# A change to a kernel

A Trainium2 kernel in Tile for eight cores. Each change is traced through the code before it is run; then its result is given, and at the end why.

## The inputs

From the reference program:

~~~python
D_MODEL = 1024
BATCH = 1
SEQ = 1024
DEPTH = 2
GRID_W = 64
CTX_LEN = 256
HEAD_DIM = 64
Q_BLOCK = 128
WINDOW = 128
ROPE_THETA = 10000.0
RMS_EPS = 1e-6
GN_EPS = 64e-5
N_EVEN = (DEPTH + 1) // 2
N_ODD = DEPTH // 2
A_HEADS = D_MODEL // (2 * HEAD_DIM)
A_KV_HEADS = A_HEADS // 4
B_HEADS = D_MODEL // (2 * HEAD_DIM)
B_LORA = 64
A_WIDTH = A_HEADS * HEAD_DIM
A_KV_WIDTH = A_KV_HEADS * HEAD_DIM
B_WIDTH = B_HEADS * HEAD_DIM
B_PROJ = 3 * B_WIDTH + 4 * B_LORA
EVEN_IN = A_WIDTH + 2 * A_KV_WIDTH + B_PROJ + A_WIDTH + B_WIDTH
EVEN_MIX = A_WIDTH + B_WIDTH
C_HEADS = D_MODEL // HEAD_DIM
C_KV_HEADS = C_HEADS // 4
C_WIDTH = C_HEADS * HEAD_DIM
C_KV_WIDTH = C_KV_HEADS * HEAD_DIM
ODD_IN = C_WIDTH + 2 * C_KV_WIDTH + C_WIDTH
kernel_name = 'hybrid_dit_gqa_rwkv7_swa_prefix'
_drawn_inputs = setup_float32
def setup_float32(seed: int = 0) -> dict:
    key = jax.random.key(0)
    ks = jax.random.split(key, 27)
    f32 = jnp.float32
    D = D_MODEL
    def nrm(k, shape, s):
        return jax.random.normal(k, shape, f32) * s
    return {
        'x': nrm(ks[0], (BATCH, SEQ, D), 1.0),
        'c': nrm(ks[1], (BATCH, D), 1.0),
        'ctx': nrm(ks[2], (BATCH, CTX_LEN, D), 1.0),
        'c_ctx': nrm(ks[3], (D,), 1.0),
        'w_mod': nrm(ks[4], (DEPTH, D, 3 * D), 0.5 * D ** -0.5),
        'b_mod': nrm(ks[5], (DEPTH, 3 * D), 0.01),
        'g_pre': 1.0 + nrm(ks[6], (DEPTH, D), 0.05),
        'g_post': 1.0 + nrm(ks[7], (DEPTH, D), 0.05),
        'w_in_even': nrm(ks[8], (N_EVEN, D, EVEN_IN), D ** -0.5),
        'w_out_even': nrm(ks[9], (N_EVEN, EVEN_MIX, D), EVEN_MIX ** -0.5),
        'qn_a': 1.0 + nrm(ks[10], (N_EVEN, HEAD_DIM), 0.05),
        'kn_a': 1.0 + nrm(ks[11], (N_EVEN, HEAD_DIM), 0.05),
        'mu_b': jax.random.uniform(ks[12], (N_EVEN, B_PROJ), f32, 0.1, 0.9),
        'w0_b': nrm(ks[13], (N_EVEN, 2, B_WIDTH), 0.5),
        'w2_b': nrm(ks[14], (N_EVEN, 2, B_LORA, B_WIDTH), B_LORA ** -0.5),
        'a0_b': nrm(ks[15], (N_EVEN, 2, B_WIDTH), 0.5),
        'a2_b': nrm(ks[16], (N_EVEN, 2, B_LORA, B_WIDTH), B_LORA ** -0.5),
        'kk_b': 0.85 + nrm(ks[17], (N_EVEN, B_WIDTH), 0.05),
        'ka_b': 1.0 + nrm(ks[18], (N_EVEN, B_WIDTH), 0.05),
        'rk_b': nrm(ks[19], (N_EVEN, B_HEADS, HEAD_DIM), 0.1),
        'gn_w_b': 1.0 + nrm(ks[20], (N_EVEN, B_WIDTH), 0.05),
        'gn_b_b': nrm(ks[21], (N_EVEN, B_WIDTH), 0.01),
        'w_in_odd': nrm(ks[22], (N_ODD, D, ODD_IN), D ** -0.5),
        'w_out_odd': nrm(ks[23], (N_ODD, C_WIDTH, D), C_WIDTH ** -0.5),
        'qn_c': 1.0 + nrm(ks[24], (N_ODD, HEAD_DIM), 0.05),
        'kn_c': 1.0 + nrm(ks[25], (N_ODD, HEAD_DIM), 0.05),
        'sink_c': nrm(ks[26], (N_ODD, C_HEADS), 0.5),
    }
def setup_float32(seed=0):
    import zlib
    import numpy as np
    out = dict(_drawn_inputs(seed))
    spreads = {}
    factors = {'g_post': 2.842,
     'qn_a': 8.0,
     'kn_a': 8.0,
     'kk_b': 6.764,
     'ka_b': 2.721,
     'gn_w_b': 4.337,
     'gn_b_b': 8.0,
     'qn_c': 8.0,
     'kn_c': 8.0,
     'sink_c': 8.0}
    for name, (base, spread) in spreads.items():
        noise = np.random.default_rng([zlib.crc32(name.encode()), seed]).standard_normal(out[name].shape)
        drawn = base * np.exp(spread * noise) if base else spread * noise
        out[name] = __import__('jax').numpy.asarray(drawn.astype(out[name].dtype))
    for name, factor in factors.items():
        out[name] = (out[name] * factor).astype(out[name].dtype)
    return out
def setup_inputs():
    return {k: jnp.asarray(v).astype(jnp.bfloat16) for k, v in setup_float32(0).items()}
~~~

## The kernel

This version passes the check below. Parts that the changes do not touch are left out, as marked.

~~~python
from contextlib import ExitStack
import numpy as np
import concourse.bass as bass
from concourse import mybir
from concourse.libnrt import PhysicalAddress, get_dma_mask_from_physical, logical_to_physical_core_id
F32 = mybir.dt.float32
F16 = mybir.dt.float16
BF = mybir.dt.bfloat16
FR = mybir.dt.float32r
AF = mybir.ActivationFunctionType
ALU = mybir.AluOpType
AX = mybir.AxisListType
GROUPS = [list(range(8))]
ALL8 = ("core_a", "core_b", "hbm")
DECAY = float(np.exp(-0.5))
NCH = 20
LT = {
    "xt": ((128, 1024), BF, 0, 10), "ct": ((128, 256), BF, 0, 10),
    "wmod0": ((128, 8, 384), BF, 0, 0), "wmod1": ((128, 8, 384), BF, 5, 9),
    "wq": ((128, 8, 768), BF, 0, 3), "wz": ((128, 8, 256), BF, 0, 1),
    "wh": ((128, 8, 3, 128), BF, 0, 2), "ex": ((128, 8, 8, 128), F16, 0, 2), "ec": ((128, 8, 8, 32), F16, 0, 2), "h0": ((128, 8, 160), F16, 0, 3),
    "w2": ((128, 2, 128), BF, 0, 4), "gq": ((128, 3, 64), F32, 0, 3),
# ... lines 23 to 29 left out
    "rd": ((128, 1280), F16, 4, 4), "kd": ((128, 1280), F16, 4, 4), "kkf": ((128, 2, 512), F16, 4, 4),
    "sqk": ((64, 1, 512), BF, 4, 4), "kk": ((128, 2, 512), F16, 4, 4), "km": ((128, 1280), F16, 4, 4),
    "bb": ((128, 2, 512), F16, 4, 4), "Pd": ((128, 2, 512), F32, 4, 4),
    "Pi": ((128, 2, 512), F32, 4, 4), "ka16": ((128, 2, 512), F16, 4, 4), "Pe": ((128, 2, 512), F16, 4, 4),
    "Pp": ((128, 2, 512), F32, 4, 4),
    "be": ((128, 2, 512), F16, 4, 4), "ke": ((128, 2, 512), F16, 4, 4), "prod": ((128, 1280), F16, 4, 4),
    "kr": ((128, NCH, 128), FR, 4, 6), "bdb": ((128, NCH, 128), FR, 0, 5), "bdk": ((128, NCH, 128), FR, 0, 5),
    "dg": ((128, NCH, 2, 64), F16, 0, 6), "bv": ((64, 1280), F16, 4, 8),
    "Vt": ((128, NCH, 64), F16, 4, 8), "KB": ((128, NCH, 128), F16, 4, 6), "bT": ((128, NCH, 64), F16, 4, 6),
    "kT": ((128, NCH, 64), F16, 4, 6), "AE": ((128, NCH, 128), F16, 4, 8), "BD": ((128, NCH, 128), F16, 4, 8),
    "Xn": ((128, NCH, 128), F16, 4, 8), "MN": ((128, NCH, 128), F16, 4, 7), "GT": ((128, NCH, 64), F16, 4, 8),
    "St": ((128, NCH, 64), F16, 4, 8), "ob": ((128, NCH, 64), F16, 6, 8), "mix": ((128, 1280), F16, 6, 10),
    "qa": ((128, 1280), F16, 0, 9), "ka": ((128, 1280), F16, 0, 9), "va": ((128, 10, 66), F16, 0, 9),
    "vct": ((64, 256), F16, 0, 9), "pt": ((128, 10, 512), F16, 2, 9),
# ... lines 44 to 52 left out
    "pt1b": ((128, 5, 512), F16, 12, 12), "mix1": ((128, 16, 64), F16, 12, 13), "mT1": ((128, 8, 128), F16, 13, 13),
    "eo": ((128, 8, 1024), BF, 13, 14), "mk": ((128, 4, 128), BF, 5, 12),
    "junk0": ((128, 1024), BF, 0, 0), "xh0": ((128, 1024), F16, 0, 0), "chh0": ((128, 256), F16, 0, 0),
    "xT0": ((128, 8, 128), F16, 0, 0), "xTc": ((128, 8, 32), F16, 0, 0), "wx": ((128, 2, 8, 3, 128), F16, 0, 2),
    "junk1": ((128, 1024), BF, 11, 11), "xh1": ((128, 1024), F16, 11, 11), "chh1": ((128, 256), F16, 11, 11),
    "xT1": ((128, 8, 160), F16, 11, 11),
    "qrawa": ((128, 10, 64), F16, 3, 3), "qt2a": ((128, 10, 64), F16, 3, 3), "qsqa": ((128, 10, 64), F32, 3, 3),
    "qrawk": ((128, 4, 64), F16, 11, 11), "qt2k": ((128, 4, 64), F16, 11, 11), "qsqk": ((128, 4, 64), F32, 11, 11),
    "qrawq": ((128, 16, 64), F16, 11, 11), "qt2q": ((128, 16, 64), F16, 11, 11), "qsqq": ((128, 16, 64), F32, 11, 11),
    "ci": ((128, 8, 64), F32, 4, 4),
    "junk2": ((128, 1024), BF, 10, 13),
}
def _masks():
    import ml_dtypes
    i = np.arange(128)
    m = np.zeros((8, 128, 4, 128), np.float32)
    left = np.where(i[None] >= i[:, None], 0.0, -1e30)
    right = np.where(i[None] <= i[:, None], 0.0, -1e30)
    for c in range(8):
        lf = left if c > 0 else np.full((128, 128), -1e30)
        rt = right if c < 7 else np.full((128, 128), -1e30)
        m[c, :, 0], m[c, :, 1], m[c, :, 2], m[c, :, 3] = lf, rt, lf.T, rt.T
    return m.astype(ml_dtypes.bfloat16)
def _layout(lt):
    size = {}
    for n, (sh, dt, a, b) in lt.items():
        e = 4 if dt in (F32, FR) else 2
        size[n] = (int(np.prod(sh[1:])) * e + 31) // 32 * 32
    placed, off = [], {}
    for n in sorted(lt, key=lambda k: -size[k]):
        a, b = lt[n][2:]
        busy = sorted((o, o + z) for o, z, c, d in placed if not (b < c or d < a))
        o = 0
        for lo, hi in busy:
            if o + size[n] <= lo:
                break
            o = max(o, hi)
        off[n] = o
        placed.append((o, size[n], a, b))
    return off, max(o + z for o, z, _, _ in placed)
def input_shard_spec():
    return {
# ... lines 95 to 108 left out
def _tables():
# ... lines 110 to 118 left out
    p = np.arange(128)
    i64 = np.arange(64)
    c16 = {}
    c16["ident"] = np.eye(128)
    c16["istackh"] = 0.5 * (p[:, None] % 64 == i64[None])
    c16["istack"] = (p[:, None] % 64 == i64[None]).astype(np.float32)
    j = p % 64
    fwd = (p < 64)[:, None]
    strict = np.where(fwd, j[:, None] < i64[None], j[:, None] > i64[None])
    incl = np.where(fwd, j[:, None] <= i64[None], j[:, None] >= i64[None])
    c16["mgram"] = np.concatenate([strict, incl], 1).astype(np.float32)
    for m in (2, 4, 8, 16, 32):
        same = (j[:, None] // (2 * m)) == (i64[None] // (2 * m))
        rb = (j[:, None] // m) % 2
        cb = (i64[None] // m) % 2
        low = np.where(fwd, (rb == 1) & (cb == 0), (rb == 0) & (cb == 1))
        c16["lv%d" % m] = -(same & low).astype(np.float32)
    same = (j[:, None] // 2) == (i64[None] // 2)
    c16["lv1"] = -(same & strict).astype(np.float32)
    c16["selr"] = ((p[:, None] < 64) & (p[:, None] % 64 == p[None] % 64)).astype(np.float32)
    c16["selk"] = ((p[:, None] >= 64) & (p[:, None] % 64 == p[None] % 64)).astype(np.float32)
    c16["half"] = np.full((128, 64), 0.5)
    off, parts, o = {}, [], 0
    for k, v in c16.items():
        off[k] = (o, v.shape[1])
        o += v.shape[1]
        parts.append(v)
    return rope, np.concatenate(parts, 1).astype(np.float16), off
def kernel(tc, ins, outs):
    nc = tc.nc
    V, S, G, T, SY = nc.vector, nc.scalar, nc.gpsimd, nc.tensor, nc.sync
    rope_np, c16_np, off = _tables()
    HALF = (slice(0, 64), slice(64, 128))
    def coll(pairs):
        outs_ = [o for o, _, _ in pairs]
        with tc.collective(replica_groups=GROUPS, shared_outs=outs_, sems=1) as cc:
            n = 0
            for o, i, kw in pairs:
                cc.remote_dma_broadcast_einops(o, i, remote_sem=cc.sems[0], **kw)
                n += 16
            cc.wait_inc(cc.sems[0], n, acquire=outs_)
    with (
        tc.sbuf_pool(name="cst", bufs=1) as cp,
        tc.sbuf_pool(name="big", bufs=1) as bp,
        tc.sbuf_pool(name="wk", bufs=2) as wk,
        tc.psum_pool(name="psA", bufs=2) as psA,
        tc.psum_pool(name="psB", bufs=3) as psB,
        tc.psum_pool(name="psC", bufs=1) as psC,
    ):
        def pa(shape, dt=F32):
            return psA.tile(shape, dt, name="pa", tag="pa")
        def pb(shape, dt=F32):
            return psB.tile(shape, dt, name="pb", tag="pb")
        def ps(shape, dt=F32):
            return psC.tile(shape, dt, name="ps", tag="ps", bufs=2)
        def pin(ins):
            return tc.keep_in_program_order(ins)
        def act(out, in_, f=AF.Copy, **kw):
            return S.activation(out, in_, f, **kw)
        loff, ltot = _layout(LT)
        tiles = {}
        def M(n):
            if n not in tiles:
                sh, dt = LT[n][:2]
                tiles[n] = bp.tile(list(sh), dt, name=n, offset=loff[n])
            return tiles[n]
        va1 = cp.tile([38, 128], BF, name="va1")
        vb1 = cp.tile([48, 128], BF, name="vb1")
        xt, ct, wmod0 = M("xt"), M("ct"), M("wmod0")
        ident = cp.tile([128, 128], F16, name="ident")
        I16 = ident[:]
        jm = cp.tile([128, 128], F32, name="jm")
        jn = (np.arange(128)[:, None] % 32 == np.arange(128)[None] % 32).astype(np.float32)
        c16 = cp.tile([128, c16_np.shape[1]], F16, name="c16")
        rope = cp.tile([128, 128], F32, name="rope")
        W = ins["w_in_even"][0]
        wq, wz, wh = M("wq"), M("wz"), M("wh")
        def wl(dst, src, eng=SY):
            eng.dma_start(out=dst, in_=src.rearrange("(k p) f -> p k f", p=128))
        SY.dma_start(out=xt[:], in_=ins["x"][0])
        S.dma_start(out=va1[0:8, :], in_=ins["c"].rearrange("o (k p) -> (o k) p", p=128))
# ... lines 200 to 202 left out
        S.dma_start(out=ident[:], in_=nc.inline_tensor(np.eye(128, dtype=np.float16), name="identt")[:, :])
        G.dma_start(out=jm[:], in_=nc.inline_tensor(jn, name="jmt")[:, :])
        G.dma_start(out=va1[16:32, :], in_=ins["g_pre"].rearrange("l (k p) -> (l k) p", p=128))
        G.dma_start(out=va1[32:38, :], in_=ins["b_mod"].rearrange("l (k p) -> (l k) p", p=128))
# ... lines 207 to 209 left out
        def C(k, a=0, b=None):
            o, n = off[k]
            return c16[:, o + a:o + (n if b is None else b)]
        neghalf = cp.tile([128, 16], F32, name="neghalf")
        V.memset(neghalf[:], -0.5)
        wpow = cp.tile([128, 1], F32, name="wpow")
# ... lines 216 to 220 left out
        zf = cp.tile([128, 64], F32, name="zf")
        V.memset(zf[:], 0.0)
        V.memset(gq[:], 1.0)
        def bdzero(t):
            for lo in (0, 64):
                pin(G.tensor_copy(t[lo:lo + 64, :, 64 - lo:128 - lo], zf[lo:lo + 64, :].unsqueeze(1).to_broadcast((64, NCH, 64))))
# ... lines 227 to 229 left out
        bdzero(bdb)
        def rsqrt(dst, src, n, lo=0, hi=128):
            G.tensor_tensor(dst, src, neghalf[lo:hi, 0:n], op=ALU.pow)
        va16 = cp.tile([38, 128], F16, name="va16")
# ... lines 234 to 236 left out
        vA = cp.tile([128, 38], F32, name="vA")
        V.tensor_copy(vA[:], pv[:])
        sc = cp.tile([128, 16], F32, name="sc")
        act(sc[:], vA[:, 0:16], AF.Tanh, scale=0.5)
        V.tensor_scalar(sc[:], sc[:], 0.5, 0.5, op0=ALU.mult, op1=ALU.add)
        cs = cp.tile([128, 8, 2], F16, name="cs")
        V.tensor_tensor(cs[:].rearrange("p k s -> p s k"), sc[:].rearrange("p (s k) -> p s k", s=2), vA[:, 0:16].rearrange("p (s k) -> p s k", s=2), op=ALU.mult)
        gs = cp.tile([128, 2, 2, 8], F32, name="gs")
        mo = cp.tile([128, 2, 2, 24], F32, name="mo")
        def mod_mm(l, wm):
            pm = pa([128, 3, 2])
            for b in range(3):
                for k in range(8):
                    T.matmul(pm[:, b, :], wm[:, k, 128 * b:128 * b + 128], cs[:, k, :], start=(k == 0), stop=(k == 7))
            my = cp.tile([128, 3, 2], F32, name="mymod%d" % l)
            V.tensor_tensor(my[:], pm[:], vA[:, 32 + 3 * l:35 + 3 * l].unsqueeze(2).to_broadcast((128, 3, 2)), op=ALU.add)
            return my
        def mod_ag(l, my):
            mod = cp.tile([128, 8, 6], F32, name="mod%d" % l)
            coll([(mod[:], my[:].rearrange("p b s -> p (b s)"), dict(repeat="R p f -> S p R f"))])
            V.tensor_copy(mo[:, l].rearrange("p s (r b) -> p r b s", b=3), mod[:].rearrange("p r (b s) -> p r b s", s=2))
            V.scalar_tensor_tensor(gs[:, l], mo[:, l, :, 8:16], 1.0, vA[:, 16 + 8 * l:24 + 8 * l].unsqueeze(1).to_broadcast((128, 2, 8)), op0=ALU.add, op1=ALU.mult)
            return mod
        def norm_rs(src_x, src_c, l):
            st = wk.tile([128, 4], F32, name="nst", tag="nst")
            junk = M("junk%d" % l)
            act(junk[:], src_x, AF.Square, accum_out=st[:, 0:1])
            act(junk[:, 0:256], src_c, AF.Square, accum_out=st[:, 2:3])
            pj = ps([128, 1])
            T.matmul(pj[:], jm[:], st[:, 2:3], start=True, stop=True)
            V.tensor_copy(st[:, 1:2], pj[:])
            V.tensor_scalar(st[:, 0:2], st[:, 0:2], 1.0 / 1024, 1e-6, op0=ALU.mult, op1=ALU.add)
            rs = wk.tile([128, 2], F32, name="nrs", tag="nrs")
            rsqrt(rs[:], st[:, 0:2], 2)
            return rs
# ... lines 272 to 289 left out
        def modulate(xc, l):
            h, (x, c) = M("h%d" % l), xc
            for k in range(8):
                V.tensor_scalar(h[:, k, 0:128], x[:, k, :], gs[:, l, 0, k:k + 1], mo[:, l, 0, k:k + 1], op0=ALU.mult, op1=ALU.add)
            hc = h[:, :, 128:160]
            V.tensor_tensor(hc, c[:, :, :], gs[:, l, 1, :].unsqueeze(2).to_broadcast((128, 8, 32)), op=ALU.mult)
            V.tensor_tensor(hc, hc, mo[:, l, 1, 0:8].unsqueeze(2).to_broadcast((128, 8, 32)), op=ALU.add)
            return h
# ... lines 298 to 301 left out
        for slot, half, base in ((0, 0, 768), (0, 1, 1280), (1, 0, 1792), (1, 1, 3072), (2, 0, 2560)):
# ... lines 303 to 325 left out
        wx, mo16 = M("wx"), cp.tile([128, 8, 2], F16, name="mo16")
# ... lines 327 to 333 left out
        hb = cp.tile([128, 3, 2], F32, name="hb")
        phb = pa([128, 3, 2])
        for slot in range(3):
# ... lines 337 to 339 left out
        for row, nm in ((0, "kk_b"), (1, "ka_b"), (2, "gn_w_b"), (3, "gn_b_b")):
# ... lines 341 to 353 left out
        qkn = cp.tile([128, 4, 64], BF, name="qkn")
# ... lines 355 to 357 left out
        e4 = cp.tile([128, 4, 128], F16, name="e4")
# ... lines 359 to 362 left out
        snkb = cp.tile([128, 16], BF, name="snkb")
        SY.dma_start(out=snkb[:], in_=bass.AP(ins["sink_c"], 0, [[0, 128], [1, 16]]))
        wl(wq[:], W[:, 0:768])
        vb16 = cp.tile([48, 128], F16, name="vb16")
# ... lines 367 to 369 left out
        vB = cp.tile([128, 48], F32, name="vB")
        V.tensor_copy(vB[:], pv2[:])
        V.tensor_copy(vB[64:128, 0:5], vB[0:64, 0:5])
        snk = cp.tile([128, 16], F32, name="snk")
        pin(V.tensor_copy(snk[:], snkb[:]))
        gn = cp.tile([128, 4, 64], F32, name="gn")
        pin(V.tensor_copy(gn[:].rearrange("p g (e i) -> p g i e", e=2), qkn[:].rearrange("p g (i e) -> p g i e", e=2)))
        ct_ = cp.tile([128, 4, 2, 64], F16, name="ct_")
# ... lines 378 to 383 left out
        V.tensor_copy(gq[96:128, 0], gn[96:128, 1, :])
        def dei(ap):
            return ap.rearrange("p (h i e) -> p h e i", i=32, e=2)
        def qknorm(pq, nh, gains, out, name):
# ... lines 388 to 393 left out
            ss = wk.tile([128, nh], F32, name="qss", tag="qss" + name)
            V.tensor_reduce(ss[:], sq[:], axis=AX.X, op=ALU.add)
            V.tensor_scalar(ss[:], ss[:], 1.0 / 64, 1e-6, op0=ALU.mult, op1=ALU.add)
            rs = wk.tile([128, nh], F32, name="qrs", tag="qrs" + name)
# ... lines 398 to 412 left out
        SEG = ((0, 512, 1), (512, 512, 513), (1024, 256, 1027))
        def heads_mm(slot, i):
            p = ps([128, 512])
            for k in range(8):
                if i < 2:
                    T.matmul(p[:], wx[:, 0, k, slot, :], ex[:, 4 * i:4 * i + 4, k, :], start=(k == 0), stop=(k == 7))
                else:
                    T.matmul(p[:, 0:256], wx[:, 1, k, slot, :], ec[:, :, k, :], start=(k == 0), stop=(k == 7))
            return p
        mut = cp.tile([128, 4, 2], F32, name="mut")
        for j in range(4):
            V.tensor_scalar(mut[:, j, 0:1], vB[:, 7 + j:8 + j], -1.0, 1.0, op0=ALU.mult, op1=ALU.add)
            V.tensor_scalar(mut[:, j, 1:2], vB[:, 7 + j:8 + j], 0.5, None, op0=ALU.mult)
        mixw = M("mixw")
        for j, (src, col, parts, n) in enumerate(((C("selr"), 0, 128, 128), (C("selk"), 0, 128, 128), (I16, 1, 64, 64), (I16, 2, 128, 128), (w2[:, 1, :], 3, 128, 128))):
            for e in range(2):
                V.tensor_scalar(mixw[0:parts, 2 * j + e, 0:n], src[0:parts, 0:n], mut[0:parts, col, e:e + 1], None, op0=ALU.mult)
        def mixmm(p, j, pad, po, n, parts=128, m=128):
            T.matmul(p, mixw[0:parts, 2 * j, 0:m], pad[0:parts, po:po + n], start=True, stop=False)
            T.matmul(p, mixw[0:parts, 2 * j + 1, 0:m], pad[0:parts, po - 1:po - 1 + n], start=False, stop=False)
            T.matmul(p, mixw[0:parts, 2 * j + 1, 0:m], pad[0:parts, po + 1:po + 1 + n], start=False, stop=True)
        gate = M("gate")
        for i in (2, 0, 1):
            for slot in range(3):
                o, n, po = SEG[i]
                hp = heads_mm(slot, i)
                bias = hb[:, slot, i // 2:i // 2 + 1]
                if slot < 2:
                    act(pads[slot][:, po:po + n], hp[:, 0:n], AF.Identity, bias=bias)
                else:
                    gau = wk.tile([64, 512], F16, name="gau", tag="gau", bufs=1)
                    act(gau[:, 0:n], hp[0:64, 0:n], AF.Identity, bias=bias[0:64])
                if slot > 0:
                    gsrc = pads[1][64:128, po:po + n] if slot == 1 else gau[:, 0:n]
                    gt = wk.tile([128, 512], F16, name="gt", tag="gt")
                    gt = gt[64:128] if slot == 1 else gt[0:64]
                    act(gt[:, 0:n], gsrc, AF.Tanh, scale=0.5)
                    V.scalar_tensor_tensor(gate[:, 2 - slot, o:o + n], gt[:, 0:n], 1.0, gsrc, op0=ALU.add, op1=ALU.mult)
        qka, qkc, vx = M("qka"), M("qkc"), M("vx")
        pq = pb([128, 512])
        pk = pb([128, 256])
        for k in range(8):
            pin(T.matmul(pq[:], h0[:, k, 0:128], wq[:, k, 0:512], start=(k == 0), stop=(k == 7)))
        for k in range(8):
            pin(T.matmul(pk[:], h0[:, k, 0:128], wq[:, k, 512:768], start=(k == 0), stop=(k == 7)))
# ... lines 458 to 463 left out
        cr = wk.tile([128, 3, 64], F32, name="cr", tag="cr", bufs=1)
        act(cr[:], pc_[:], AF.Square)
        cst = wk.tile([128, 2, 3], F32, name="cst_", tag="cst_")
        V.tensor_reduce(cst[:, 0], cr[:], axis=AX.X, op=ALU.add)
        V.tensor_scalar(cst[:, 0], cst[:, 0], 1.0 / 64, 1e-6, op0=ALU.mult, op1=ALU.add)
        rsqrt(cst[:, 1], cst[:, 0], 3)
        V.memset(cst[96:128, 1, 1:3], 1.0)
        V.tensor_tensor(cr[:], gq[:], cst[:, 1].unsqueeze(2).to_broadcast((128, 3, 64)), op=ALU.mult)
        pcd = pc_[:].rearrange("p h d -> p (h d)")
        V.tensor_tensor(qkc[0:96].rearrange("p h (e i) -> p h e i", e=2), dei(pcd[0:96]), cr[0:96].rearrange("p h (e i) -> p h e i", e=2), op=ALU.mult)
        V.tensor_tensor(qkc[96:128, 0:1].rearrange("p h (e i) -> p h e i", e=2), dei(pcd[96:128, 0:64]), cr[96:128, 0:1].rearrange("p h (e i) -> p h e i", e=2), op=ALU.mult)
        V.tensor_copy(qkc[96:128, 1:3], pc_[96:128, 1:3])
        snd, ksnd, vsnd, hc = M("snd"), M("ksnd"), M("vsnd"), M("hc")
        p1 = pb([64, 8, 128], F16)
        for h in range(8):
            T.transpose(p1[:, h, :], qka[:, h, :], I16)
        act(snd[:], p1[:])
        p2 = pa([64, 3, 4, 32], F16)
# ... lines 482 to 487 left out
        for g in range(2):
            act(ksnd[:, 4 * g:4 * g + 4, 0:128], p3[:, g, :].unsqueeze(1).to_broadcast((64, 4, 128)))
            G.tensor_copy(ksnd[:, 4 * g:4 * g + 4, 128:160], hc[:, 8 + g, :].unsqueeze(1).to_broadcast((64, 4, 32)))
            G.tensor_copy(ksnd[:, 4 * g:4 * g + 4, 160:192], hc[:, 10 + g, :].unsqueeze(1).to_broadcast((64, 4, 32)))
            G.tensor_copy(vsnd[:, 4 * g:4 * g + 4, :], vx[:, g, :].unsqueeze(1).to_broadcast((128, 4, 64)))
        A2A = dict(rearrange="R p S f -> S p (R f)")
        coll([(qa[0:64, 0:1024], snd[:], A2A),
# ... lines 495 to 499 left out
        onesb = cp.tile([128, 1], BF, name="onesb")
        V.memset(onesb[:], 1.0)
        idr = cp.tile([128, 128], FR, name="idr")
        V.tensor_copy(idr[:], I16)
        wa0 = cp.tile([128, 2], F32, name="wa0")
        V.tensor_scalar(wa0[:], vB[:, 5:7], 0.5, None, op0=ALU.mult)
        kac = cp.tile([128, 2], F32, name="kac")
        V.tensor_scalar(kac[:, 0:1], vB[:, 1:2], 0.5, None, op0=ALU.mult)
        V.tensor_scalar(kac[:, 1:2], vB[:, 1:2], -0.5, 1.0, op0=ALU.mult, op1=ALU.add)
        rmask = cp.tile([128, 8, 64], F16, name="rmask")
        V.memset(rmask[:], 1.0)
        V.memset(rmask[0:64, :, 0:1], 0.0)
        V.memset(rmask[64:128, :, 63:64], 0.0)
        rmf = rmask[:].rearrange("p c t -> p (c t)")
        rd, kd, km = M("rd"), M("kd"), M("km")
        prod, kr, dg, bv, vm = M("prod"), M("kr"), M("dg"), M("bv"), M("vm")
        Vt, KB, bT, kT = M("Vt"), M("KB"), M("bT"), M("kT")
        AE, BD, Xn, MN, GT, St = M("AE"), M("BD"), M("Xn"), M("MN"), M("GT"), M("St")
        PC = cp.tile([128, NCH], F32, name="PC")
        def c3(ap):
            return ap.rearrange("p (c t) -> p c t", t=64)
        par = [0]
        ROT = ("th16", "sg", "ta", "kkf", "sqk", "kk", "bb", "Pd", "Pi", "Pp", "ka16", "Pe", "be", "ke")
        def streams(o, n, po):
            sl = slice(o, o + n)
            par[0] += 1
            th16, sg, ta, kkf, sqk, kk, bb, Pd, Pi, Pp, ka16, Pe, be, ke = [M(x)[:, par[0] % M(x).shape[1], 0:n] for x in ROT]
            c0, nch = o // 64, n // 64
            cs_ = slice(c0, c0 + nch)
            p = ps([128, 512])
            mixmm(p[:, 0:n], 1, pads[0], po, n)
            act(kd[:, sl], p[:, 0:n])
            V.tensor_scalar(kkf, kd[:, sl], vB[:, 0:1], None, op0=ALU.mult)
            act(sqk, kkf[0:64], AF.Square)
            pss = ps([128, 4])
            nt = n // 128
            for i in range(nt):
                T.matmul(pss[:, i:i + 1], sqk[:, 128 * i:128 * i + 128], onesb[0:64, :], start=True, stop=True)
            ssk = wk.tile([128, 4], F32, name="ssk", tag="ssk")
            V.tensor_scalar(ssk[:, 0:nt], pss[:, 0:nt], 1e-24, None, op0=ALU.max)
            ivk = wk.tile([128, 4], F32, name="ivk", tag="ivk")
            rsqrt(ivk[:, 0:nt], ssk[:, 0:nt], nt)
            ivr = wk.tile([128, 4], FR, name="ivr", tag="ivr")
            V.tensor_copy(ivr[:, 0:nt], ivk[:, 0:nt])
            p = ps([128, 512])
            mixmm(p[:, 0:n], 3, ez[:, 0, :], po, n)
            act(th16, p[:, 0:n], AF.Tanh)
            p = ps([128, 512])
            T.matmul(p[:, 0:n], w2[:, 0, :], th16, start=True, stop=True)
            act(sg, p[:, 0:n], AF.Tanh, scale=0.5, bias=wa0[:, 0:1])
# ... lines 550 to 552 left out
            V.tensor_tensor_scan(cif[0:64, 0:n], rmf[0:64, 0:n], sg[0:64], 0.0, op0=ALU.mult, op1=ALU.add)
            V.tensor_tensor_scan(cif[64:128, n - 1::-1] if n == 512 else cif[64:128, 0:n][:, ::-1], rmf[64:128, 0:n][:, ::-1], sg[64:128][:, ::-1], 0.0, op0=ALU.mult, op1=ALU.add)
            act(Pd, cif[:, 0:n], AF.Exp, scale=-DECAY)
            act(Pi, cif[:, 0:n], AF.Exp, scale=DECAY)
# ... lines 557 to 563 left out
            V.tensor_copy(PC[64:128, cs_], Pv[64:128, :, 0])
            p = ps([128, 512])
            mixmm(p[:, 0:n], 4, ez[:, 1, :], po, n)
            act(ta, p[:, 0:n], AF.Tanh, scale=0.5, bias=wa0[:, 1:2])
            p = ps([128, 512])
            mixmm(p[:, 0:n], 0, pads[0], po, n)
            act(rd[:, sl], p[:, 0:n])
            p = ps([128, 512])
            for q in range(nt):
                T.matmul(p[:, 128 * q:128 * q + 128], ivr[:, q:q + 1].to_broadcast((128, 128)), idr[:], start=True, stop=True)
            V.tensor_tensor(kk, kkf, p[:, 0:n], op=ALU.mult)
            V.tensor_tensor(kr[:, cs_, 0:64], c3(kk), Ppv, op=ALU.mult)
            G.tensor_tensor(ka16, kk, Pp, op=ALU.mult)
            V.tensor_scalar(km[:, sl], ta, kac[:, 0:1], kac[:, 1:2], op0=ALU.mult, op1=ALU.add)
            V.tensor_tensor(km[:, sl], km[:, sl], kd[:, sl], op=ALU.mult)
            V.tensor_scalar(ta, ta, 0.5, 0.5, op0=ALU.mult, op1=ALU.add)
            V.tensor_tensor(bb, ta, kk, op=ALU.mult)
            for h in HALF:
                V.tensor_tensor(bdb[h, cs_, h], c3(bb[h]), c3(Pi[h]), op=ALU.mult)
            V.tensor_tensor(kr[:, cs_, 64:128], c3(rd[:, sl]), Pv, op=ALU.mult)
            for h in HALF:
                V.tensor_tensor(bdk[h, cs_, h], c3(km[h, sl]), c3(Pi[h]), op=ALU.mult)
            pcb = PC[:, cs_].unsqueeze(2).to_broadcast((128, nch, 64))
            G.tensor_tensor(c3(Pe), c3(Pi), pcb, op=ALU.mult)
            V.tensor_tensor(be, bb, Pe, op=ALU.mult)
            V.tensor_tensor(ke, km[:, sl], Pe, op=ALU.mult)
            G.tensor_tensor(dg[:, cs_, 0, :], C("istack").unsqueeze(1).to_broadcast((128, nch, 64)), pcb, op=ALU.mult)
            p = ps([64, 512])
            mixmm(p[:, 0:n], 2, pads[1], po, n, 64, 64)
            act(vm[:, sl], p[:, 0:n])
            p = ps([128, 8, 64], F16)
            for q in range(nch):
                for lo in (0, 64):
                    T.transpose(p[lo:lo + 64, q, :], vm[:, o + 64 * q:o + 64 * q + 64], I16[0:64, 0:64])
            act(Vt[:, cs_, :], p[:, 0:nch])
            for src, dst in ((ka16, KB[:, cs_, 0:64]), (be, bT[:, cs_, :]), (ke, kT[:, cs_, :])):
                p = ps([128, 8, 64], F16)
                for q in range(nch):
                    for h in HALF:
                        T.transpose(p[h, q, :], src[h, 64 * q:64 * q + 64], I16[h, h])
                act(dst, p[:, 0:nch])
        mg = C("mgram").unsqueeze(1).to_broadcast((128, 4, 128))
        ist = C("istack").unsqueeze(1).to_broadcast((128, 4, 64))
        def algebra(batches):
            TTs, Ys = {}, {}
            def newTT(c0, m):
                TTs[c0] = wk.tile([128, 4, 2, 64], F16, name="TT", tag="TT%d" % c0)
                return TTs[c0]
            for c0 in batches:
                cs_ = slice(c0, c0 + 4)
                for nm, dst in (("b", AE), ("k", BD)):
                    p = pb([128, 4, 128])
                    for q in range(4):
                        T.matmul(p[:, q, :], bd[nm][:, c0 + q, :], kr[:, c0 + q, :], start=True, stop=True)
                    V.tensor_tensor(dst[:, cs_, :], p[:], mg, op=ALU.mult)
                TT = newTT(c0, 1)
                l1 = C("lv1").unsqueeze(1).to_broadcast((128, 4, 64))
                V.tensor_tensor(TT[:, :, 1, :], AE[:, cs_, 0:64], l1, op=ALU.mult)
                V.tensor_tensor(TT[:, :, 1, :], TT[:, :, 1, :], ist, op=ALU.add)
                p = pb([128, 4, 64], F16)
                for q in range(4):
                    for h in HALF:
                        T.transpose(p[h, q, :], TT[h, q, 1, :], I16[h, h])
                act(TT[:, :, 0, :], p[:])
            for m in (2, 4, 8, 16, 32):
                for c0 in batches:
                    TT = TTs[c0]
# ... lines 631 to 634 left out
                    Y = Ys[c0] = wk.tile([128, 4, 64], F16, name="Y", tag="Y%d" % c0, bufs=1)
                    V.tensor_tensor(Y[:], p[:], C("lv%d" % m).unsqueeze(1).to_broadcast((128, 4, 64)), op=ALU.mult)
                for c0 in batches:
                    TT, Y = TTs[c0], Ys[c0]
# ... lines 639 to 645 left out
                    TT = newTT(c0, m)
                    act(TT[:], p[:])
            for c0 in batches:
                p = pb([128, 4, 64])
                for q in range(4):
                    for h in HALF:
                        T.matmul(p[h, q, :], BD[h, c0 + q, 0:64], Vt[h, c0 + q, :], start=True, stop=True)
                act(KB[:, c0:c0 + 4, 64:128], p[:])
            for c0 in batches:
                p = pb([128, 4, 128])
                for q in range(4):
                    for h in HALF:
                        T.matmul(p[h, q, :], TTs[c0][h, q, 1, :], KB[h, c0 + q, :], start=True, stop=True)
                act(Xn[:, c0:c0 + 4, :], p[:], scale=-1.0)
            for c0 in batches:
                cs_ = slice(c0, c0 + 4)
                p = pb([128, 4, 128])
                T.matmul(p[:].rearrange("p c f -> p (c f)"), I16, dg[:, cs_].rearrange("p c s f -> p (c s f)"), start=True, stop=False, skip_group_check=True)
                for q in range(4):
                    c = c0 + q
                    for h in HALF:
                        T.matmul(p[h, q, 0:64], Xn[h, c, 0:64], bT[h, c, :], start=False, stop=True, skip_group_check=True)
                        T.matmul(p[h, q, 64:128], bT[h, c, :], Xn[h, c, 64:128], start=False, stop=False, skip_group_check=True)
                        T.matmul(p[h, q, 64:128], kT[h, c, :], Vt[h, c, :], start=False, stop=True, skip_group_check=True)
                act(MN[:, cs_, :], p[:])
                p = pb([128, 4, 64])
                T.matmul(p[:], idr[:], kr[:, cs_, 64:128], start=True, stop=False, skip_group_check=True)
                for q in range(4):
                    for h in HALF:
                        T.matmul(p[h, q, :], Xn[h, c0 + q, 0:64], AE[h, c0 + q, 64:128], start=False, stop=True, skip_group_check=True)
                V.tensor_copy(GT[:, cs_, :], p[:])
        def bonus(o, n):
            sl = slice(o, o + n)
            V.tensor_scalar(prod[:, sl], rd[:, sl], vB[:, 4:5], None, op0=ALU.mult)
            V.tensor_tensor(prod[:, sl], prod[:, sl], km[:, sl], op=ALU.mult)
            p = pb([64, 512])
            T.matmul(p[:, 0:n], C("half"), prod[:, sl], start=True, stop=True)
            V.tensor_tensor(bv[:, sl], p[:, 0:n], vm[:, sl], op=ALU.mult)
        streams(*SEG[2])
        algebra((16,))
        streams(*SEG[0])
        algebra((0, 4))
        streams(*SEG[1])
        algebra((12, 8))
        for o, n, po in SEG:
            bonus(o, n)
        mk, wmod1 = M("mk"), M("wmod1")
        SY.dma_start(out=mk[:], in_=nc.inline_tensor(_masks(), name="mkt")[bass.ds(pid, 1)].rearrange("o p s f -> p (o s) f"))
        wl(wmod1[:], ins["w_mod"][1])
        woe, wodd, woo = M("woe"), M("wodd"), M("woo")
        for d in range(2):
            SY.dma_start(out=woe[64 * d:64 * d + 64], in_=ins["w_out_even"][0, 512 * d:512 * d + 512].rearrange("(h p) f -> p h f", p=64))
        wl(wodd[:, :, 1024:1536], ins["w_in_odd"][0, :, 1024:1536])
        wl(wodd[:, :, 0:1024], ins["w_in_odd"][0, :, 0:1024])
        wl(wodd[:, :, 1536:2560], ins["w_in_odd"][0, :, 1536:2560])
        wl(woo[:], ins["w_out_odd"][0])
        fo = list(range(16, 20)) + list(range(16))
        bo = [19, 18, 17, 16] + list(range(15, -1, -1))
        V.memset(St[0:64, fo[0], :], 0.0)
        V.memset(St[64:128, bo[0], :], 0.0)
        for i in range(NCH - 1):
            for h, order in zip(HALF, (fo, bo)):
                c, nx = order[i], order[i + 1]
                p = ps([128, 64])
                T.matmul(p[h, :], MN[h, c, 0:64], St[h, c, :], start=True, stop=True)
                V.tensor_tensor(St[h, nx, :], p[h, :], MN[h, c, 64:128], op=ALU.add)
        ob, mix = M("ob"), M("mix")
        zl = cp.tile([1, 640], F16, name="zl")
        V.memset(zl[:], 0.0)
        mst = cp.tile([128, 4, NCH], F32, name="mst")
        for g0 in (4, 12, 16, 0):
            n = 8 if g0 in (4, ) else 4
            p = pb([128, 8, 64])
            T.matmul(p[:].rearrange("p c f -> p (c f)"), zl[:, 0:128], zl[:, 128:640], start=True, stop=False, skip_group_check=True)
            for q in range(n):
                c = g0 + q
                for h in HALF:
                    T.matmul(p[h, q, :], BD[h, c, 64:128], Vt[h, c, :], start=False, stop=False, skip_group_check=True)
                    T.matmul(p[h, q, :], AE[h, c, 64:128], Xn[h, c, 64:128], start=False, stop=False, skip_group_check=True)
                    T.matmul(p[h, q, :], GT[h, c, :], St[h, c, :], start=False, stop=True, skip_group_check=True)
            gsl = slice(g0, g0 + n)
            yb = wk.tile([128, 8, 64], F32, name="yb", tag="s512", bufs=3)
            act(yb[:, 0:n, :], p[:, 0:n, :])
            V.tensor_reduce(mst[:, 0, gsl], yb[:, 0:n, :], axis=AX.X, op=ALU.add)
            V.tensor_scalar(mst[:, 0, gsl], mst[:, 0, gsl], 1.0 / 64, None, op0=ALU.mult)
            V.tensor_tensor(yb[:, 0:n, :], yb[:, 0:n, :], mst[:, 0, gsl].unsqueeze(2).to_broadcast((128, n, 64)), op=ALU.subtract)
            sq = wk.tile([128, 8, 64], F32, name="ysq", tag="s512", bufs=3)
            act(sq[:, 0:n, :], yb[:, 0:n, :], AF.Square)
            V.tensor_reduce(mst[:, 1, gsl], sq[:, 0:n, :], axis=AX.X, op=ALU.add)
            V.tensor_scalar(mst[:, 1, gsl], mst[:, 1, gsl], 1.0 / 64, 64e-5, op0=ALU.mult, op1=ALU.add)
            rsqrt(mst[:, 2, gsl], mst[:, 1, gsl], n)
            V.tensor_tensor(ob[:, gsl, :], yb[:, 0:n, :], mst[:, 2, gsl].unsqueeze(2).to_broadcast((128, n, 64)), op=ALU.mult)
        for i, (o, n, po) in enumerate(SEG):
            p = pb([64, 512])
            for q in range(n // 64):
                T.matmul(p[:, 64 * q:64 * q + 64], ob[:, o // 64 + q, :], C("istackh"), start=True, stop=True)
            t = wk.tile([64, 512], F32, name="obt", tag="s512", bufs=3)
            V.scalar_tensor_tensor(t[:, 0:n], p[:, 0:n], vB[0:64, 2:3], bv[:, o:o + n], op0=ALU.mult, op1=ALU.add)
            V.scalar_tensor_tensor(mix[64:128, o:o + n], t[:, 0:n], vB[0:64, 3:4], gate[:, 1, o:o + n], op0=ALU.add, op1=ALU.mult)
        p = pa([128, 2, 64], F16)
        for j in range(2):
            T.transpose(p[:, j, :], vct[:, 128 * j:128 * j + 128], I16[0:64, 0:64])
        V.tensor_copy(va[:, 8:10, 0:64], p[:])
        mx = cp.tile([128, 4, 12], F32, name="mx")
        for b, (qo, qn, kts) in enumerate(((0, 512, range(10)), (512, 512, range(10)), (1024, 256, (8, 9)))):
            nq = qn // 128
            m16 = wk.tile([128, 4], F16, name="m16", tag="m16")
            if nq < 4:
                V.memset(m16[:], 0.0)
            for i in range(nq):
                qs = qa[:, qo + 128 * i:qo + 128 * i + 128]
                segs = ((0, 512), (512, 512), (1024, 256)) if b < 2 else ((1024, 256),)
                for j, (o, n) in enumerate(segs):
                    p = pa([128, 512])
                    T.matmul(p[:, 0:n], qs, ka[:, o:o + n], start=True, stop=True)
                    V.tensor_reduce(mx[:, j, 4 * b + i:4 * b + i + 1], p[:, 0:n], axis=AX.X, op=ALU.max)
            cl = slice(4 * b, 4 * b + nq)
            if b < 2:
                V.tensor_tensor(mx[:, 0, cl], mx[:, 0, cl], mx[:, 1, cl], op=ALU.max)
                V.tensor_tensor(mx[:, 0, cl], mx[:, 0, cl], mx[:, 2, cl], op=ALU.max)
            V.tensor_scalar(m16[:, 0:nq], mx[:, 0, cl], 0.125, None, op0=ALU.mult)
            p = pa([128, 128], F16)
            T.transpose(p[64:68, :], m16[:], I16)
            V.tensor_tensor(qa[64:68, qo:qo + qn].rearrange("p (r f) -> p r f", r=nq), e4[64:68, 0:nq], p[64:68, :].unsqueeze(1).to_broadcast((4, nq, 128)), op=ALU.mult)
            po_ = psC.tile([128, 4, 65], F32, name="pv", tag="pv")
            pt = M("pt")
# ... lines 772 to 778 left out
            dn = wk.tile([128, 4], F32, name="dn", tag="dn")
            V.reciprocal(dn[:, 0:nq], po_[:, 0:nq, 64])
            oa = wk.tile([128, 4, 64], F16, name="oa", tag="oa")
# ... lines 782 to 787 left out
        gp = cp.tile([128, 2, 2, 8], F16, name="gp")
# ... lines 789 to 806 left out
        def out_proj(lhs, w, res, gi, dst):
            p0, p1_ = pb([128, 512]), pb([128, 512])
            st = wk.tile([128, 4], F32, name="ost", tag="ost")
# ... lines 810 to 827 left out
        cst2 = wk.tile([128, 4], F32, name="cst2", tag="cst2")
# ... lines 829 to 846 left out
        ck = wk.tile([64, 2, 64], F32, name="ck", tag="ck", bufs=1)
        act(ck[:].rearrange("p h d -> p (h d)"), pc1[0:64], AF.Square)
        cks = wk.tile([64, 2, 2], F32, name="cks", tag="cks")
# ... lines 850 to 886 left out
        for j in range(2):
# ... lines 888 to 891 left out
            gt = wk.tile([128, 512], F32, name="gt1", tag="s512", bufs=3)
# ... lines 893 to 905 left out
        mx1 = cp.tile([128, 2, 16], F32, name="mx1")
        es1 = cp.tile([128, 16], F32, name="es1")
        mix1 = M("mix1")
        for g in range(4):
# ... lines 910 to 922 left out
            m161 = wk.tile([128, 4], F16, name="m161", tag="m16")
# ... lines 924 to 937 left out
            po_ = psC.tile([128, 4, 65], F32, name="pv", tag="pv")
# ... lines 939 to 941 left out
            dn = wk.tile([128, 4], F32, name="dn", tag="dn")
            V.scalar_tensor_tensor(dn[:], es1[:, gsl], 2.0, po_[:, :, 64], op0=ALU.mult, op1=ALU.add)
            V.reciprocal(dn[:], dn[:])
            ot = wk.tile([128, 4, 64], F32, name="ot1", tag="s512", bufs=3)
# ... lines 946 to 955 left out
        SL = [slice(256 * q, 256 * q + 256) for q in range(4)]
        with tc.collective(replica_groups=GROUPS, shared_outs=[eo[:, 1:8]], sems=4) as cc:
            for arm in tc.SwitchCoreId([mybir.EngineType.Pool, mybir.EngineType.SP], n=128):
# ... lines 959 to 961 left out
                if rank == 0:
                    cc.wait_entry_barrier(synchronizes=[eo[:, 1:8]])
                    n = sum(bin(m).count("1") for m in masks[1:])
                    for q, sl in enumerate(SL):
                        cc.wait_inc(cc.sems[q], n, acquire=[eo[:, 1:8, sl]])
                        SY.dma_start(out=ov[:, :, sl], in_=eo[:, :, sl])
                else:
# ... lines 969 to 972 left out
~~~

## The check

Each version is built for the chip and then run in the instruction-level simulator with its race detector on. The run must end, and the outputs must be finite and agree with the reference within bounds. A version can fail by a data race, a semaphore race, a deadlock, NaN or inf, wrong values, a read of memory that it has not written, or a refusal by the build. The simulator fills memory that was never written with NaN and refuses most reads of bytes that still belong to an earlier tile. Tile gives a tile its slot at its first write; tiles of one tag take their slots in the order in which the code first writes them, while other ready work may be reordered; a deadlock over slots is found when the kernel is built. The race detector takes semaphore waits and drains, with what follows from them, as order. Queue order serves between TensorE's matmuls and transposes, except in the row-tile case below; on another engine it does not order a compute instruction's write after an earlier compute instruction's read, whatever the distance. It also counts as data races, when nothing orders them, two engines on one PSUM bank and 32-partition quadrant, reads included; two matmuls from different row tiles of one tiling mode into one bank and quadrant; and two Pool instructions in which different Q7 cores both read or both write the same 16 partitions, the cores being counted from each operand's start partition. A wait on an engine's compute instruction covers its earlier compute instructions. Most reads of SBUF or PSUM bytes last written under another tensor's name are refused, padding included.

## Change 1, to the kernel above

~~~diff
--- before.py
+++ after.py
@@ -59,6 +59,7 @@
     "qrawa": ((128, 10, 64), F16, 3, 3), "qt2a": ((128, 10, 64), F16, 3, 3), "qsqa": ((128, 10, 64), F32, 3, 3),
     "qrawk": ((128, 4, 64), F16, 11, 11), "qt2k": ((128, 4, 64), F16, 11, 11), "qsqk": ((128, 4, 64), F32, 11, 11),
     "qrawq": ((128, 16, 64), F16, 11, 11), "qt2q": ((128, 16, 64), F16, 11, 11), "qsqq": ((128, 16, 64), F32, 11, 11),
+    "gau": ((64, 512), F16, 2, 2), "gtt": ((128, 512), F16, 2, 2),
     "ci": ((128, 8, 64), F32, 4, 4),
     "junk2": ((128, 1024), BF, 10, 13),
 }
@@ -137,6 +138,7 @@
     c16["lv1"] = -(same & strict).astype(np.float32)
     c16["selr"] = ((p[:, None] < 64) & (p[:, None] % 64 == p[None] % 64)).astype(np.float32)
     c16["selk"] = ((p[:, None] >= 64) & (p[:, None] % 64 == p[None] % 64)).astype(np.float32)
+    c16["cent"] = (p[:, None] == i64[None]) - 1.0 / 64
     c16["half"] = np.full((128, 64), 0.5)
     off, parts, o = {}, [], 0
     for k, v in c16.items():
@@ -440,12 +442,11 @@
                 if slot < 2:
                     act(pads[slot][:, po:po + n], hp[:, 0:n], AF.Identity, bias=bias)
                 else:
-                    gau = wk.tile([64, 512], F16, name="gau", tag="gau", bufs=1)
+                    gau = M("gau")
                     act(gau[:, 0:n], hp[0:64, 0:n], AF.Identity, bias=bias[0:64])
                 if slot > 0:
                     gsrc = pads[1][64:128, po:po + n] if slot == 1 else gau[:, 0:n]
-                    gt = wk.tile([128, 512], F16, name="gt", tag="gt")
-                    gt = gt[64:128] if slot == 1 else gt[0:64]
+                    gt = M("gtt")[64:128] if slot == 1 else M("gtt")[0:64]
                     act(gt[:, 0:n], gsrc, AF.Tanh, scale=0.5)
                     V.scalar_tensor_tensor(gate[:, 2 - slot, o:o + n], gt[:, 0:n], 1.0, gsrc, op0=ALU.add, op1=ALU.mult)
         qka, qkc, vx = M("qka"), M("qkc"), M("vx")
@@ -591,10 +592,10 @@
             p = ps([64, 512])
             mixmm(p[:, 0:n], 2, pads[1], po, n, 64, 64)
             act(vm[:, sl], p[:, 0:n])
-            p = ps([128, 8, 64], F16)
+            p = ps([128, 8, 64])
             for q in range(nch):
                 for lo in (0, 64):
-                    T.transpose(p[lo:lo + 64, q, :], vm[:, o + 64 * q:o + 64 * q + 64], I16[0:64, 0:64])
+                    T.matmul(p[lo:lo + 64, q, :], vm[:, o + 64 * q:o + 64 * q + 64], C("cent")[0:64], start=True, stop=True)
             act(Vt[:, cs_, :], p[:, 0:nch])
             for src, dst in ((ka16, KB[:, cs_, 0:64]), (be, bT[:, cs_, :]), (ke, kT[:, cs_, :])):
                 p = ps([128, 8, 64], F16)
@@ -681,6 +682,9 @@
             p = pb([64, 512])
             T.matmul(p[:, 0:n], C("half"), prod[:, sl], start=True, stop=True)
             V.tensor_tensor(bv[:, sl], p[:, 0:n], vm[:, sl], op=ALU.mult)
+            G.tensor_scalar(bv[:, sl], bv[:, sl], vB[0:64, 3:4], None, op0=ALU.add)
+            G.tensor_tensor(bv[:, sl], bv[:, sl], gate[:, 1, sl], op=ALU.mult)
+            G.tensor_scalar(gate[:, 1, sl], gate[:, 1, sl], vB[0:64, 2:3], None, op0=ALU.mult)
         streams(*SEG[2])
         algebra((16,))
         streams(*SEG[0])
@@ -713,35 +717,37 @@
         zl = cp.tile([1, 640], F16, name="zl")
         V.memset(zl[:], 0.0)
         mst = cp.tile([128, 4, NCH], F32, name="mst")
-        for g0 in (4, 12, 16, 0):
-            n = 8 if g0 in (4, ) else 4
+        for s0, n in ((0, 8), (8, 6), (14, 4), (18, 2)):
             p = pb([128, 8, 64])
-            T.matmul(p[:].rearrange("p c f -> p (c f)"), zl[:, 0:128], zl[:, 128:640], start=True, stop=False, skip_group_check=True)
+            pf = p[:].rearrange("p c f -> p (c f)")[:, 0:64 * n]
+            T.matmul(pf, zl[:, 0:128], zl[:, 128:128 + 64 * n], start=True, stop=False, skip_group_check=True)
             for q in range(n):
-                c = g0 + q
-                for h in HALF:
+                for h, order in zip(HALF, (fo, bo)):
+                    c = order[s0 + q]
                     T.matmul(p[h, q, :], BD[h, c, 64:128], Vt[h, c, :], start=False, stop=False, skip_group_check=True)
                     T.matmul(p[h, q, :], AE[h, c, 64:128], Xn[h, c, 64:128], start=False, stop=False, skip_group_check=True)
+            for q in range(n):
+                for h, order in zip(HALF, (fo, bo)):
+                    c = order[s0 + q]
                     T.matmul(p[h, q, :], GT[h, c, :], St[h, c, :], start=False, stop=True, skip_group_check=True)
-            gsl = slice(g0, g0 + n)
-            yb = wk.tile([128, 8, 64], F32, name="yb", tag="s512", bufs=3)
-            act(yb[:, 0:n, :], p[:, 0:n, :])
-            V.tensor_reduce(mst[:, 0, gsl], yb[:, 0:n, :], axis=AX.X, op=ALU.add)
-            V.tensor_scalar(mst[:, 0, gsl], mst[:, 0, gsl], 1.0 / 64, None, op0=ALU.mult)
-            V.tensor_tensor(yb[:, 0:n, :], yb[:, 0:n, :], mst[:, 0, gsl].unsqueeze(2).to_broadcast((128, n, 64)), op=ALU.subtract)
+            gsl = slice(s0, s0 + n)
             sq = wk.tile([128, 8, 64], F32, name="ysq", tag="s512", bufs=3)
-            act(sq[:, 0:n, :], yb[:, 0:n, :], AF.Square)
+            act(sq[:, 0:n, :], p[:, 0:n, :], AF.Square)
             V.tensor_reduce(mst[:, 1, gsl], sq[:, 0:n, :], axis=AX.X, op=ALU.add)
             V.tensor_scalar(mst[:, 1, gsl], mst[:, 1, gsl], 1.0 / 64, 64e-5, op0=ALU.mult, op1=ALU.add)
             rsqrt(mst[:, 2, gsl], mst[:, 1, gsl], n)
-            V.tensor_tensor(ob[:, gsl, :], yb[:, 0:n, :], mst[:, 2, gsl].unsqueeze(2).to_broadcast((128, n, 64)), op=ALU.mult)
-        for i, (o, n, po) in enumerate(SEG):
+            V.tensor_tensor(ob[:, gsl, :], p[:, 0:n, :], mst[:, 2, gsl].unsqueeze(2).to_broadcast((128, n, 64)), op=ALU.mult)
+        def blk(ap):
+            return ap.rearrange("p (a f) -> p a f", f=256)
+        for bl, chs in ((slice(4, 5), range(16, 20)), (slice(1, 3), range(4, 12)), (slice(0, 4, 3), (0, 1, 2, 3, 12, 13, 14, 15))):
             p = pb([64, 512])
-            for q in range(n // 64):
-                T.matmul(p[:, 64 * q:64 * q + 64], ob[:, o // 64 + q, :], C("istackh"), start=True, stop=True)
-            t = wk.tile([64, 512], F32, name="obt", tag="s512", bufs=3)
-            V.scalar_tensor_tensor(t[:, 0:n], p[:, 0:n], vB[0:64, 2:3], bv[:, o:o + n], op0=ALU.mult, op1=ALU.add)
-            V.scalar_tensor_tensor(mix[64:128, o:o + n], t[:, 0:n], vB[0:64, 3:4], gate[:, 1, o:o + n], op0=ALU.add, op1=ALU.mult)
+            for q, c in enumerate(chs):
+                T.matmul(p[:, 64 * q:64 * q + 64], ob[0:64, fo.index(c), :], C("istackh")[0:64], start=True, stop=False)
+                T.matmul(p[:, 64 * q:64 * q + 64], ob[64:128, bo.index(c), :], C("istackh")[64:128], start=False, stop=True)
+            n = 64 * len(chs)
+            t = wk.tile([64, 512], F16, name="obt", tag="obt", bufs=2)
+            V.tensor_tensor(blk(t[:, 0:n]), blk(p[:, 0:n]), blk(gate[:, 1, :])[:, bl, :], op=ALU.mult)
+            V.tensor_tensor(blk(mix[64:128, :])[:, bl, :], blk(t[:, 0:n]), blk(bv[:, :])[:, bl, :], op=ALU.add)
         p = pa([128, 2, 64], F16)
         for j in range(2):
             T.transpose(p[:, j, :], vct[:, 128 * j:128 * j + 128], I16[0:64, 0:64])
~~~

### Trace

1. Hunks in order.
- `LT`: adds `gau` (1024 bytes) and `gtt` (1024 bytes), both at stage 2.
- `_tables`: adds `cent`, 64 columns of `c16`, 128 bytes per partition.
- Heads loop: `gau` and `gt` leave the `wk` tags and become single `M` tiles.
- `streams`: the V transposes become F32 matmuls against `cent`, into a `ps` tile of [128, 8, 64].
- `bonus`: three Pool instructions on `bv` and `gate[:, 1]`.
- Output loop: groups (0,8), (8,6), (14,4), (18,2) by scan step; `yb` and its mean removed; `ob` indexed by scan step.
- Combination: two K=64 matmuls per chunk in place of one K=128; new tag `obt`; `blk` views.

2. `gau` and `gtt`: who writes before the read? Slot 1 writes `M("gtt")[64:128]` with `act(gt[:, 0:n], gsrc, AF.Tanh, scale=0.5)`, then V reads the same 0:n. Slot 2 writes `gau`, then `gtt[0:64]`, and reads those. Every read range was written in the same trip, under the same name. One buffer replaces two, so the next trip's write waits for V's read, an order that Tile tracks. `_layout` is printed: it gives disjoint bytes to tensors whose stages overlap, and all uses fall in the heads loop, before the stage 3 names such as `qrawa`. The inputs still start together: `gt[64:128]` with `pads[1][64:128]`, and `gt[0:64]` with `gau`. Space: at most 2 KiB more in `big`, and 2 KiB in `obt`, against 3 KiB freed from `wk`. That is small growth.

3. `cent`: entries 1 − 1/64 = 0.984375 and −1/64, exact in fp16. The matmul takes lhsT `vm[:, o + 64 * q:...]` (64 channels by 64 tokens) and rhs `C("cent")[0:64]`, so the output is tokens by channels with the channel mean removed. The PSUM tile is 8 × 64 × 4 = 2048 bytes, one bank. `lo` = 0 and `lo` = 64 both use rows 0–63 of the array, so there is one row tile with two column tiles. Each region is written by one `start=True` matmul, so a cleared bit loses no sum. The unwritten part for n = 256 (q = 4 to 7) is not read: `p[:, 0:nch]`.

4. Does removing the mean up front give the same norm? `Vt` feeds `KB[..., 64:128]`, hence `Xn[..., 64:128]`, the `kT`·`Vt` term of `MN[..., 64:128]`, the `St` chain that starts at zero, and `BD`·`Vt`. Each is linear in the value channel and mixes only tokens or key channels. Thus y has zero channel mean up to fp16 rounding, and `AF.Square` of `p` gives the variance. The bonus still takes the uncentred `vm`, as the bonus is added after the norm. The algebra holds for the printed lines; part of `algebra` is left out.

5. `bonus`: `bv` becomes (bv + gn_b)·gate, then gate becomes gate·gn_w. The old result (p·gn_w + bv + gn_b)·gate equals p·gate′ + bv′. Rows 2 and 3 of `vB` are `gn_w_b` and `gn_b_b`. All operands are in SBUF and start at partition 0, so each Q7 core touches its own 16 partitions. The in-place chain is ordered by Tile. The declaration of `gate` is left out; its printed uses put the B half at index 1 on 64 partitions.

6. Output loop, steps by hand. Trip one: s0 = 0, n = 8, forward chunks 16–19 and 0–3, backward 19–16 and 15–12. Trip two: steps 8–13, 384 columns. Last: steps 18 and 19, 128 columns, with `zl[:, 128:256]`. The zero matmul has `start=True` over exactly the columns used, setting the bits for 64·n columns; later matmuls add. The counts 8 + 6 + 4 + 2 make 20. Half 0 reads rows 0–63 and writes `p[0:64]`; half 1 reads rows 64–127 and writes `p[64:128]`. Those two row tiles stay in different quadrants. `mst[:, 0]` is no longer written, nor is it read here.

7. Combination, indices. `blk` cuts 1280 into five blocks of 256. `slice(4, 5)` is chunks 16–19, `slice(1, 3)` is 4–11, and `slice(0, 4, 3)` is blocks 0 and 3, chunks 0–3 and 12–15. These agree with `chs`. For c = 16, `fo.index` is 0 and `bo.index` is 3, both written in trip one. V takes one PSUM input in each instruction, which is legal.

8. Combination, row tiles. For each q the two lines are `ob[0:64, fo.index(c), :], C("istackh")[0:64], start=True, stop=False` and `ob[64:128, bo.index(c), :], C("istackh")[64:128], start=False, stop=True`. Do both write one place? Both outputs are `p[:, 64 * q:64 * q + 64]`, with `p` of [64, 512]: partitions 0–63, quadrants 0 and 1, one bank. The first has K = 64 from partition 0 and M = 64, tile position (0, 0). The second has K = 64 from partition 64 and M = 64, position (64, 0). They share a 64 by 64 tiling mode and differ in row tile. The Trainium skill's PSUM page says that different row tiles cannot access the same bank at once, that software must synchronise them, and that such writes raise a collision or give silently wrong sums.

9. Does a line order them? They are adjacent on TensorE with no other engine's instruction between, so no cross-engine wait comes between them. Tile gives two TensorE instructions queue order only, and that order does not cover different row tiles of one tiling mode. The old matmul used all 128 rows at once and had no second row tile. The first trip already has the pair at q = 0 (c = 16), and the next chunk's rows 0–63 matmul follows the rows 64–127 one, so the conflict repeats through 4, 8 and 8 chunks.

10. Remaining places: `obt` has two slots for three trips, each read by the next V line, so a slot frees. `mix[64:128]` is written across all five blocks. Both close.

11. Weighing: the algebra, indices, spaces and Pool accesses hold. The unordered row-tile pair into one bank and quadrant is present on every schedule and is the first fault met. The forecast is a data race on the combination's PSUM tile.

Verdict before the run: it fails with a data race (chance of passing: 4 in 100).

### Result

The version failed with a data race.

~~~text
concourse.bass_interp.WorkerRaceCondition: Worker process crashed during simulation: 1 (exit code 1), 2 (exit code 1), 3 (exit code 1), 4 (exit code 1), 5 (exit code 1), 6 (exit code 1), 7 (exit code 1), 8 (exit code 1)
Worker 1 raised bass_rust.PsumBankConflict: PSUM bank conflict (core 0): PE WRITE(pb_2560) and the earlier PE WRITE(pb_2560) both use PSUM bank 4, partitions 0-31, and nothing orders them: the earlier instruction is PE instruction #3122 and engine PE is only synchronized with PE instructions through #3110. PSUM collision: two Tensor Engine matmuls from different row tiles (stationary operands at SBUF partitions 0 and 64, tiling mode 64x64) write the same PSUM bank quadrant (partitions 0-63 and 0-63) without ordering. The PE array runs different row tiles of one tiling mode concurrently; on trn [cut]
Prior Instruction I-2561 :  PE Matmult wait:S[DVE_88]>=296 out=[dt.float32@pb_2560_set:[[512, 64], [1, 64]]] in=[dt.float16@c16_119_set+128:[[1152, 64], [1, 64]], dt.float16@ob_2403_set:[[1280, 64], [1, 64]]] start_tensor_calc=True stop_tensor_calc=False tile_size=(64, 64) tile_position=(0, 0) ldweights=False  layer=timed_kernel
Current Instruction I-2562 :  PE Matmult out=[dt.float32@pb_2560_set:[[512, 64], [1, 64]]] in=[dt.float16@c16_119_set+73856:[[1152, 64], [1, 64]], dt.float16@ob_2403_set+82112:[[1280, 64], [1, 64]]] start_tensor_calc=False stop_tensor_calc=True tile_size=(64, 64) tile_position=(64, 0) ldweights=False  layer=timed_kernel
Prior Instruction Traceback:
File "kernel.py", line 745, in kernel
T.matmul(p[:, 64 * q:64 * q + 64], ob[0:64, fo.index(c), :], C("istackh")[0:64], start=True, stop=False)
~~~

## Trying a fix

Step 8 found this: I-2561 reads `ob` from partition 0 (tile position (0, 0)), I-2562 from partition 64 (position (64, 0)), and both write `pb_2560`. The offset +82112 = 64·1280 + 3·64 is step 3, so c = 16. The repair must give both products one row tile.

~~~diff
--- before.py
+++ after.py
@@ -735,5 +735,5 @@
             act(sq[:, 0:n, :], p[:, 0:n, :], AF.Square)
             V.tensor_reduce(mst[:, 1, gsl], sq[:, 0:n, :], axis=AX.X, op=ALU.add)
-            V.tensor_scalar(mst[:, 1, gsl], mst[:, 1, gsl], 1.0 / 64, 64e-5, op0=ALU.mult, op1=ALU.add)
+            V.tensor_scalar(mst[:, 1, gsl], mst[:, 1, gsl], 4.0 / 64, 256e-5, op0=ALU.mult, op1=ALU.add)
             rsqrt(mst[:, 2, gsl], mst[:, 1, gsl], n)
             V.tensor_tensor(ob[:, gsl, :], p[:, 0:n, :], mst[:, 2, gsl].unsqueeze(2).to_broadcast((128, n, 64)), op=ALU.mult)
@@ -743,6 +743,6 @@
             p = pb([64, 512])
             for q, c in enumerate(chs):
-                T.matmul(p[:, 64 * q:64 * q + 64], ob[0:64, fo.index(c), :], C("istackh")[0:64], start=True, stop=False)
-                T.matmul(p[:, 64 * q:64 * q + 64], ob[64:128, bo.index(c), :], C("istackh")[64:128], start=False, stop=True)
+                T.matmul(p[:, 64 * q:64 * q + 64], ob[:, fo.index(c), :], C("selr", 0, 64), start=True, stop=False)
+                T.matmul(p[:, 64 * q:64 * q + 64], ob[:, bo.index(c), :], C("selk", 0, 64), start=False, stop=True)
             n = 64 * len(chs)
             t = wk.tile([64, 512], F16, name="obt", tag="obt", bufs=2)
~~~

Both matmuls now use all 128 rows, so queue order serves. `selr` and `selk` have zero rows for the unwanted half, whose `ob` values are written and finite. Their entries are 1, so the lost factor 0.5 moves into the norm: (4·(var + eps))^-0.5 is half the old value. No bytes are added. The remaining risk is a fault after this point, such as the accuracy of the centred fp16 path or a left-out reader of `ob`. Chance of passing: 87 in 100.

The patched version passed the check.

The run confirms that full-height stationary operands remove the row-tile pair and that the factor moved into the norm keeps the outputs within bounds; the patched version was not run on a chip. It cures the fault and keeps the change, giving up the 64-row contraction: half of each product's rows now meet zeros. "Their entries are 1" holds only on each table's diagonal of the wanted half. "The repair must give both products one row tile" is too strict: a separate PSUM tile for each row tile, with the two sums added afterwards, or a wait between the matmuls would also keep the rule. Halved selector tables in `_tables` were another place, at the cost of more `c16` columns.

## Why change 1 failed

The rule comes from the message and the Trainium skill's PSUM page alike: different row tiles of one tiling mode may not write one bank and quadrant unless software orders them, and TensorE's queue order does not. Before the change, one matmul per chunk contracted all 128 rows, so no second row tile existed.

A chip would be harmed: the page measures error 1004 at four or more fp32 columns per matmul, and these write 64.

The trace in hindsight. The forecast of a data race was right. Steps 8 and 9 decided it, and both hold: step 8 names both positions and the shared bank, and step 9 finds nothing between the two matmuls.

Two details are wrong, without effect on the verdict. Step 7 says that V takes one PSUM input in each instruction, but the second V line of the combination adds `t` and `bv`, both in SBUF. Step 5 speaks of rows 2 and 3 of `vB`, but they are its columns, as `vB[0:64, 2:3]` and `vB[0:64, 3:4]` show.

Step 4 leaned on `algebra`, partly left out, and step 5 on the unprinted shape of `gate`; both said so. The patched version keeps the `cent` matmul, the three Pool lines of `bonus` and the storage of `ob` by scan step, and it passed with them.

To carry over. When a change splits one full-height matmul into K=64 pieces that write one PSUM bank and quadrant, in the same columns or not, compare the operands' start partitions: pieces at 0 and 64 are different row tiles, and queue order does not separate their writes there.
